# A change to a kernel

A Trainium2 kernel in Tile for eight cores. Each change is traced through the code before it is run; then its result is given, and at the end why.

## The inputs

From the reference program:

~~~python
D_MODEL = 2048
BATCH = 1
SEQ = 256
DEPTH = 2
HEAD_DIM = 128
ATTN_WIDTH = D_MODEL // 2
N_Q_HEADS = ATTN_WIDTH // HEAD_DIM
N_KV_HEADS = N_Q_HEADS // 4
KV_WIDTH = N_KV_HEADS * HEAD_DIM
CONV_WIDTH = D_MODEL // 4
CONV_KERNEL = 31
SGU_WIDTH = D_MODEL // 4
SGU_HEAD_DIM = 128
SGU_HEADS = SGU_WIDTH // SGU_HEAD_DIM
CHUNK = 128
MIX_WIDTH = ATTN_WIDTH + CONV_WIDTH + SGU_WIDTH
IN_WIDTH = ATTN_WIDTH + 2 * KV_WIDTH + 2 * CONV_WIDTH + 2 * SGU_WIDTH
WINDOW = 128
BLOCK = 128
ROPE_THETA = 500000.0
ROT_DIM = HEAD_DIM // 4
D_FF = ((8 * D_MODEL // 3 + 255) // 256) * 256
EPS = 1e-6
kernel_name = "hybrid_parallel_groups_encoder"
_first_inputs = setup_float32
_narrow_inputs = setup_float32
~~~

The reference program's inputs, by name, type and shape, before any split over the cores:

~~~text
x: bfloat16 [1, 256, 2048]
mix_norm_g: bfloat16 [2, 2048]
w_in: bfloat16 [2, 2048, 3584]
sink: bfloat16 [2, 8]
conv_dw_w: bfloat16 [2, 31, 512]
conv_dw_b: bfloat16 [2, 512]
conv_ln_g: bfloat16 [2, 512]
conv_ln_b: bfloat16 [2, 512]
sgu_ln_g: bfloat16 [2, 512]
sgu_ln_b: bfloat16 [2, 512]
sgu_w: bfloat16 [2, 4, 128, 128]
sgu_b: bfloat16 [2, 4, 128]
w_out: bfloat16 [2, 2048, 2048]
ffn_norm_g: bfloat16 [2, 2048]
w_gate: bfloat16 [2, 2048, 5632]
w_up: bfloat16 [2, 2048, 5632]
w_down: bfloat16 [2, 5632, 2048]
final_norm_g: bfloat16 [2048]
~~~

## The kernel

This version passes the check below. Parts that the changes do not touch are left out, as marked.

~~~python
import numpy as np
import ml_dtypes
import concourse.bass as bass
from concourse import mybir
BF = mybir.dt.bfloat16
F32 = mybir.dt.float32
ACT = mybir.ActivationFunctionType
ALU = mybir.AluOpType
AX = mybir.AxisListType
ENG = mybir.EngineType
GROUPS = [list(range(8))]
EPS = 1e-6
SCALE = 1.0 / float(np.sqrt(128.0))
WINDOW = 4
SYNC = mybir.DependencyInfo(mybir.DependencyClass.Sync, mybir.DependencyReason.DATA)
def input_shard_spec():
    c = ("core_a", "core_b", "hbm")
    return {
        "x": (None, None, c),
        "mix_norm_g": (None, c),
        "sink": (None, c),
        "conv_dw_w": (None, None, c),
# ... lines 23 to 56 left out
def kernel(tc, ins, outs):
# ... lines 58 to 67 left out
    V, A, P, T = nc.vector, nc.scalar, nc.gpsimd, nc.tensor
    with tc.sbuf_pool(name="cst", bufs=1) as cst, tc.sbuf_pool(name="wts", bufs=1) as wp, \
# ... lines 70 to 72 left out
        def psum(dt=F32):
            if dt == F32:
                return pp.tile([128, 512], F32, tag="ps", name="ps")
            return pp.tile([128, 1024], BF, tag="ps", name="psb")
        wrm = cst.tile([128, 256], BF, name="wrm")
        V.memset(wrm[:], 0.0)
        hist = []
        def dep(inst, on):
            tc.add_manual_dep(inst.ins, on.ins.name, SYNC, reason="pacing")
        def load(o, i, after=None, window=WINDOW):
            inst = nc.sync.dma_start(out=o, in_=i)
            if window and len(hist) >= window:
                dep(inst, hist[-window])
            if after is not None:
                dep(inst, after)
            hist.append(inst)
            return inst
        def small(o, i):
            return nc.sync.dma_start(out=o, in_=i)
        GA = dict(repeat="R p f -> S p R f")
        A2A = dict(rearrange="R p S f -> S p R f")
        state = {}
        def open_block(stream, bufs, n):
            cm = tc.collective(replica_groups=GROUPS, shared_outs=bufs, sems=n, stream=stream)
            cc = cm.__enter__()
            state.update(cm=cm, cc=cc, i=0)
        def close_block():
            state["cm"].__exit__(None, None, None)
        def send(dst, src, kw=GA):
            cc = state["cc"]
            sem = cc.sems[state["i"]]
            state["i"] += 1
            inc = cc.remote_dma_broadcast_einops(dst, src, remote_sem=sem, **kw)
            cc.wait_inc(sem, inc, acquire=[dst])
        kvall = ap.tile([128, 8, 128], BF, name="kvall")
        bsc = ap.tile([128, 8, 12], F32, name="bsc")
        bss = ap.tile([128, 8, 12], F32, name="bss")
        mixall = ap.tile([128, 2, 8, 256], BF, name="mixall")
        xall = ap.tile([128, 2, 8, 256], BF, name="xall")
        xall2 = ap.tile([128, 2, 8, 256], BF, name="xall2")
        yr0 = ap.tile([128, 8, 256], BF, name="yr0")
        yr1 = [ap.tile([128, 8, 128], BF, name=f"yr1{b}") for b in range(2)]
        allp = [ap.tile([128, 8, 2], F32, name=f"allp{i}") for i in range(3)]
        fall = [xall[:, 0], xall[0:64, 1], mixall[0:64, 0]]
        open_block("L0", [kvall[:], bsc[:], bss[:], mixall[:], xall2[:], allp[0][:], allp[1][:], yr0[:], yr1[0][:], xall[:]], 16)
        identb = cst.tile([128, 128], BF, name="identb")
        g0r = cst.tile([2, 128], BF, name="g0r")
        xd = ins["x"][0].rearrange("(b p) f -> p b f", p=128)
        xown = ap.tile([128, 2, 256], BF, name="xown")
# ... lines 122 to 124 left out
        sgw = cst.tile([128, 2, 128], BF, name="sgw")
        cb = cst.tile([128, 448], BF, name="cb")
        nc.scalar.dma_start(out=sgw[:], in_=ins["sgu_w"].rearrange("l h p q -> p (l h) q"))
        nc.scalar.dma_start(out=cb[:], in_=cb_d[:, :])
        ZG = {"kv": (0, 64), "ag": (64, 192), "s": (192, 256), "u": (256, 320), "q": (320, 448)}
        PIECES = {"k": (0, 32, 1024), "v": (32, 32, 1280), "a": (64, 64, 1536), "g": (128, 64, 2048),
                  "s": (192, 64, 3072), "u": (256, 64, 2560), "q": (320, 128, 0)}
        def load_wz1(t, names, after=None, window=4):
            wd = ins["w_in"][1].rearrange("(R t p) f -> p t R f", t=2, p=128)
            for nm in names:
                o, n, src = PIECES[nm]
                load(wz[1].rearrange("p (R t) f -> p t R f", t=2)[:, t, :, o:o + n], wd[:, t, :, bass.ds(pid_s * n + src, n)], window=window, after=after)
                after = None
        qt = cst.tile([128, 2, 2, 32], F32, name="qt")
        kt = cst.tile([128, 2, 2, 32], F32, name="kt")
        prow = cst.tile([128, 128], BF, name="prow")
        cbr = cst.tile([1, 128], BF, name="cbr")
        slg = cst.tile([128, 2, 64], BF, name="slg")
        slb = cst.tile([128, 2, 64], BF, name="slb")
        sgb = cst.tile([2, 128], BF, name="sgb")
        snk = cst.tile([128, 2], BF, name="snk")
        gfb = cst.tile([128, 256], BF, name="gfb")
        def bcast(t, nm):
            small(t[:].rearrange("p l e -> p (l e)"), ins[nm].rearrange("l e -> (l e)").partition_broadcast(128))
        prow2 = cst.tile([16, 128], BF, name="prow2")
        wz = [None, wp.tile([128, 16, 448], BF, name="wz1")]
        wk = wp.tile([128, 2, 3584], BF, name="wk")
# ... lines 152 to 168 left out
        wo = wp.tile([128, 16, 256], BF, name="wo")
        wgu = {(t, c): wp.tile([128, 2, 1408], BF, name=f"wgu{t}{c}") for t in range(2) for c in range(4)}
        wdn = [wp.tile([128, 2048], BF, name=f"wdn{j}") for j in range(6)]
        def load_wo(l, after=None, window=WINDOW, part=range(4)):
            wod = ins["w_out"][l]
            ps = [(wo[:, 0:4, :], wod[0:512, :], 128), (wo[:, 4:8, :], wod[512:1024, :], 128),
                  (wo[0:64, 8:16, :], wod[1024:1536, :], 64), (wo[64:128, 8:16, :], wod[1536:2048, :], 64)]
            for i in part:
                o, src, p = ps[i]
                load(o, src.rearrange("(k p) f -> p k f", p=p), after=after, window=window)
                after = None
        def load_wgu(l, t, c, after=None, window=WINDOW, part=range(3)):
            gd = ins["w_gate"][l].rearrange("(R t p) f -> p t R f", t=2, p=128)
            ud = ins["w_up"][l].rearrange("(R t p) f -> p t R f", t=2, p=128)
            w, rs = wgu[t, c], slice(2 * c, 2 * c + 2)
            ps = [(w[:, :, 0:704], gd[:, t, rs, :]), (w[:, :, 768:1408], ud[:, t, rs, 0:640]), (w[:, :, 704:768], ud[:, t, rs, 640:704])]
            for i in part:
                load(ps[i][0], ps[i][1], after=after, window=window)
                after = None
        def load_wdn(l, j, after=None):
            n = 128 if j < 5 else 64
            load(wdn[j][0:n, :], ins["w_down"][l][128 * j:128 * j + n, :], after=after)
        onesb = cst.tile([128, 128], BF, name="onesb")
        V.memset(onesb[:], 1.0)
        onesf = cst.tile([128, 128], F32, name="onesf")
        P.memset(onesf[:], 1.0)
        mhalf = cst.tile([128, 2], F32, name="mhalf")
        V.memset(mhalf[:], -0.5)
        dum = cst.tile([128, 2], F32, name="dum")
        V.memset(dum[:], 0.0)
        cpad = cst.tile([128, 288], BF, name="cpad")
        P.memset(cpad[:], 0.0)
        mid = ap.tile([128, 6, 256], BF, name="mid")
        P.memset(mid[64:128, 5, :], 0.0)
        P.memset(wdn[5][64:128, :], 0.0)
        identf = cst.tile([128, 128], F32, name="identf")
        def act_load(f):
            A.activation(out=dum[:, 1:2], in_=dum[:, 0:1], func=f)
        act_load(ACT.Gelu)
        pidt = cst.tile([128, 2, 4], BF, name="pidt")
        V.tensor_copy(out=pidt[:, 0], in_=onesb[:, bass.ds((pid_v // 4) * 4, 4)])
        P.tensor_copy(out=pidt[:, 1], in_=onesb[:, bass.ds((pid_p // 4) * 4, 4)])
        def pow_rstd(v, name):
            r = tp.tile([128, 2], F32, name=name)
            P.tensor_tensor(out=r[:], in0=v, in1=mhalf[:], op=ALU.pow)
            return r
        def half_of(r):
            h = tp.tile([128, 2], F32, name="hr")
            V.tensor_scalar(out=h[:], in0=r[:], scalar1=0.5, scalar2=None, op0=ALU.mult)
            return h
        def scaled_r():
            h = tp.tile([128, 2], F32, name="rq")
            V.tensor_scalar(out=h[:], in0=r_tok[:], scalar1=SCALE, scalar2=None, op0=ALU.mult)
            return h
        def bc(t, shape, axis=2):
            return t.unsqueeze(axis).to_broadcast(shape)
        sq = cst.tile([128, 2, 256], BF, name="sq")
        def warm(n):
            ps = psum()
            for i in range(n):
                T.matmul(ps[:, 0:256], lhsT=wrm[:, 0:128], rhs=wrm[:], start=(i == 0), stop=(i == n - 1))
# ... lines 230 to 235 left out
        g0 = cst.tile([128, 2], F32, name="g0")
        V.tensor_copy(out=g0[:], in_=psg[:, 0:2])
        xk = tp.tile([128, 2, 256], BF, name="xk")
# ... lines 239 to 241 left out
        s0 = tp.tile([128, 2], F32, name="s0")
        for b in range(2):
            A.activation(out=sq[:, b], in_=xown[:, b], func=ACT.Square, accum_out=s0[:, b:b + 1])
        s1 = tp.tile([128, 2], F32, name="s1")
        V.tensor_scalar(out=s1[:], in0=s0[:], scalar1=1.0 / 2048, scalar2=EPS / 8, op0=ALU.mult, op1=ALU.add)
        send(allp[1][:], s1[:])
        xres = ap.tile([128, 2, 256], F32, name="xres")
        xres2 = ap.tile([128, 2, 256], F32, name="xres2")
        A.copy(out=xres[:].rearrange("p t f -> p (t f)"), in_=psx[:, 0:512])
        def z_new():
            return {g: psum() for g in ZG}
        def z_mm(zp, l, g, ts, bs, first, last, rs=range(8)):
            lo, hi = ZG[g]
            n = hi - lo
            seq = [(t, R, b) for R in rs for t in ts for b in bs]
            for i, (t, R, b) in enumerate(seq):
                T.matmul(zp[g][:, b * n:b * n + n], lhsT=xall[:, t, R, 128 * b:128 * b + 128], rhs=wz[l][:, 2 * R + t, lo:hi],
                         start=(first and i == 0), stop=(last and i == len(seq) - 1))
        def scaled_table(tab, nm, eng=V, r=None):
            r = r_tok if r is None else r
            t = tp.tile([128, 2, 2, 32], F32, name=nm)
            eng.tensor_tensor(out=t[:], in0=tab[:], in1=r[:].unsqueeze(1).unsqueeze(3).to_broadcast([128, 2, 2, 32]), op=ALU.mult)
            return t
        def rope(src, dst, tab, nm, rest):
            a = tp.tile([128, 2, 32], F32, name=nm + "a")
            s = tp.tile([128, 2, 32], F32, name=nm + "s")
            V.tensor_tensor(out=s[:, :, 0:16], in0=src[:, :, 16:32], in1=tab[:, 1, :, 0:16], op=ALU.mult)
            V.tensor_tensor(out=s[:, :, 16:32], in0=src[:, :, 0:16], in1=tab[:, 1, :, 16:32], op=ALU.mult)
            V.tensor_tensor(out=a[:], in0=src[:, :, 0:32], in1=tab[:, 0], op=ALU.mult)
            rest()
            return V.tensor_tensor(out=dst, in0=a[:], in1=s[:], op=ALU.add)
        def kv_stage(zp, ktr=None):
            kvs = tp.tile([128, 2, 64], BF, name="kvs")
            z = zp["kv"][:, 0:128].rearrange("p (b f) -> p b f", b=2)
            inst = rope(z, kvs[:, :, 0:32], ktr or scaled_table(kt, "ktr"), "k",
                        lambda: V.tensor_tensor(out=kvs[:, :, 32:64], in0=z[:, :, 32:64], in1=bc(r_tok[:], [128, 2, 32]), op=ALU.mult))
            send(kvall[:], kvs[:].rearrange("p b f -> p (b f)"))
            return inst
        def glu_stage(zp, mid_work=None):
            th = tp.tile([128, 2, 64], F32, name="th")
            z = zp["ag"][:, 0:256].rearrange("p (b f) -> p b f", b=2)
            ar = tp.tile([128, 2, 64], F32, name="ar")
            for b in range(2):
                A.activation(out=th[:, b], in_=z[:, b, 64:128], func=ACT.Tanh, scale=r_half[:, b:b + 1])
            if mid_work:
                mid_work()
            V.tensor_tensor(out=ar[:], in0=z[:, :, 0:64], in1=bc(r_tok[:], [128, 2, 64]), op=ALU.mult)
            cd = tp.tile([128, 2, 64], BF, name="cd")
            V.scalar_tensor_tensor(out=cd[:], in0=th[:], scalar=1.0, in1=ar[:], op0=ALU.add, op1=ALU.mult)
            return cd
        def conv_in(cd):
            ps = psum(BF)
            for b in range(2):
                for d in range(2):
                    T.transpose(ps[64 * d:64 * d + 64, 128 * b:128 * b + 128], cd[:, b], identb[:], tile_position=(0, 64 * d))
            V.tensor_copy(out=cpad[0:64, 15:271], in_=ps[0:64, 0:256])
            V.tensor_copy(out=cpad[64:128, 14:270], in_=ps[64:128, 0:256])
        def conv_taps(l):
            pc = psum()
            for b in range(2):
                T.matmul(pc[:, 64 * b:64 * b + 64], lhsT=onesb[0:1, :], rhs=cbr[0:1, 64 * l:64 * l + 64], start=(b == 0), stop=False)
                for m in range(16):
                    T.matmul(pc[:, 64 * b:64 * b + 64], lhsT=cpad[:, 2 * m + 128 * b:2 * m + 128 * b + 128], rhs=dcv[l][:, m, :],
                             start=False, stop=(b == 1 and m == 15))
            return pc
        def stat_send(src_of, dst, nm):
            bst = tp.tile([128, 2, 6], F32, name="bst" + nm)
            for b in range(2):
                inst = V.bn_stats(out=bst[:, b], in_=src_of(b))
            send(dst[:], bst[:].rearrange("p b s -> p (b s)"))
            return inst
        def gelu_of(zp, dst, o):
            for b in range(2):
                A.activation(out=dst[:, b, o:o + 64], in_=zp["u" if o else "s"][:, 64 * b:64 * b + 64], func=ACT.Gelu, scale=r_tok[:, b:b + 1])
        def q_stage(zp):
            z = zp["q"][:, 0:256].rearrange("p (b f) -> p b f", b=2)
            qb = tp.tile([128, 2, 128], BF, name="qb")
            rope(z, qb[:, :, 0:32], qtr, "q",
                 lambda: V.tensor_tensor(out=qb[:, :, 32:128], in0=z[:, :, 32:128], in1=bc(rq[:], [128, 2, 96]), op=ALU.mult))
            return qb
        def q_trans(qb, eng):
            ps = psum(BF)
            for b in range(2):
                T.transpose(ps[:, 128 * b:128 * b + 128], qb[:, b], identb[:])
            qT = tp.tile([128, 256], BF, name="qT")
            (eng.copy if eng is A else eng.tensor_copy)(out=qT[:], in_=ps[:, 0:256])
            return qT
        def k_stage():
            ks = tp.tile([128, 2, 128], BF, name="ks")
            vs = tp.tile([128, 2, 128], BF, name="vs")
            def kv(pid):
                return kvall[:, bass.ds((pid // 4) * 4, 4), :].rearrange("p s (b f) -> p b s f", b=2)
            V.tensor_copy(out=ks[:].rearrange("p b (s f) -> p b s f", s=4), in_=kv(pid_v)[:, :, :, 0:32])
            P.tensor_copy(out=vs[:].rearrange("p b (s f) -> p b s f", s=4), in_=kv(pid_p)[:, :, :, 32:64])
            return ks, vs
        def k_trans(ks):
            ps = psum(BF)
            for b in range(2):
                T.transpose(ps[:, 128 * b:128 * b + 128], ks[:, b], identb[:])
            kT = tp.tile([128, 256], BF, name="kT")
            V.tensor_copy(out=kT[:], in_=ps[:, 0:256])
            return kT
        def scores(l, qT, kT):
            psc = [psum(), psum()]
            for b in range(2):
                T.matmul(psc[b][:, 0:256], lhsT=identb[:], rhs=masks[b], start=True, stop=False)
                T.matmul(psc[b][:, 256:257], lhsT=identb[:], rhs=snk[:, l:l + 1], start=False, stop=False)
                T.matmul(psc[b][:, 0:256], lhsT=qT[:, 128 * b:128 * b + 128], rhs=kT[:], start=False, stop=True)
            return psc
        def softmax(psc, between):
            nm = tp.tile([128, 2], F32, name="nm")
            pe = tp.tile([128, 2, 258], BF, name="pe")
            den = tp.tile([128, 2], F32, name="den")
            for b in range(2):
                V.tensor_reduce(out=nm[:, b:b + 1], in_=psc[b][:, 0:257], axis=AX.X, op=ALU.max, negate=True)
                A.activation(out=pe[:, b, 0:257], in_=psc[b][:, 0:257], func=ACT.Exp, bias=nm[:, b:b + 1], accum_out=den[:, b:b + 1])
                if b == 0:
                    between()
            return pe, den
        def p_norm(pe, den):
            rd = tp.tile([128, 2], F32, name="rd")
            pn = tp.tile([128, 2, 256], BF, name="pn")
            ppt = [psum(BF), psum(BF)]
            for b in range(2):
                V.reciprocal(out=rd[:, b:b + 1], in_=den[:, b:b + 1])
                V.tensor_scalar(out=pn[:, b, :], in0=pe[:, b, 0:256], scalar1=rd[:, b:b + 1], scalar2=None, op0=ALU.mult)
                for k in range(2):
                    T.transpose(ppt[k][:, 128 * b:128 * b + 128], pn[:, b, 128 * k:128 * k + 128], identb[:])
            return ppt
        def p_evac(ppt):
            pts = tp.tile([128, 2, 256], BF, name="pts")
            V.tensor_copy(out=pts[:, 0], in_=ppt[0][:, 0:256])
            A.copy(out=pts[:, 1], in_=ppt[1][:, 0:256])
            return pts
        def pv(pts, vs):
            po = psum()
            for b in range(2):
                for k in range(2):
                    T.matmul(po[:, 128 * b:128 * b + 128], lhsT=vs[:, k, :], rhs=pts[:, k, 128 * b:128 * b + 128], start=(b == 0 and k == 0), stop=(b == 1 and k == 1))
            mat = tp.tile([128, 256], BF, name="mat")
            for b in range(2):
                c = slice(128 * b, 128 * b + 128)
                inst = A.copy(out=mat[:, c], in_=po[:, c])
                send(mixall[:, 0, :, c], mat[:, c])
            return inst
        def ln_stat(stats, nm):
            mv = tp.tile([128, 2, 2], F32, name="mv" + nm)
            for b in range(2):
                V.bn_aggr(out=mv[:, b, :], in_=stats[:, :, 6 * b:6 * b + 6])
            ve = tp.tile([128, 2], F32, name="ve" + nm)
            V.tensor_scalar(out=ve[:], in0=mv[:, :, 1], scalar1=1.0, scalar2=EPS, op0=ALU.mult, op1=ALU.add)
            return mv, pow_rstd(ve[:], "rs" + nm)
        def ln_apply(dst, src_of, mv, rs):
            for b in range(2):
                V.tensor_scalar(out=dst[:, b], in0=src_of(b), scalar1=mv[:, b, 0:1], scalar2=rs[:, b:b + 1], op0=ALU.subtract, op1=ALU.mult)
        def u_pre(l, guv):
            ug = tp.tile([128, 2, 64], F32, name="ug")
            uc = tp.tile([128, 2, 64], F32, name="uc")
            P.tensor_tensor(out=ug[:], in0=guv[:, :, 64:128], in1=bc(slg[:, l], [128, 2, 64], 1), op=ALU.mult)
            P.tensor_tensor(out=uc[:], in0=guv[:, :, 64:128], in1=bc(csg[:, l], [128, 2, 64], 1), op=ALU.mult)
            return ug, uc
        def sgu_mm(l, vn):
            psp = psum()
            T.matmul(psp[:, 0:128], lhsT=wsT[l][:], rhs=vn[:].rearrange("p b e -> p (b e)"), start=True, stop=True)
            return psp
        def sgu_out(mct, psp, ug, uc):
            st = tp.tile([128, 2, 64], F32, name="st")
            V.tensor_tensor(out=st[:], in0=psp[:, 0:128].rearrange("p (b e) -> p b e", b=2), in1=ug[:], op=ALU.mult)
            V.tensor_tensor(out=mct[:, :, 64:128], in0=st[:], in1=uc[:], op=ALU.add)
        def mc_stage(l, mct):
            pa, pb = psum(BF), psum(BF)
# ... lines 413 to 415 left out
            mcs = tp.tile([128, 256], BF, name="mcs")
            ht = tp.tile([64, 256], BF, name="ht")
            hh = tp.tile([64, 256], BF, name="hh")
            for b in range(2):
                c = slice(128 * b, 128 * b + 128)
                A.activation(out=ht[:, c], in_=pa[0:64, c], func=ACT.Tanh, scale=pTh[0:64, l:l + 1], bias=pTh[0:64, 2 + l:3 + l])
                V.tensor_scalar(out=hh[:, c], in0=pb[0:64, c], scalar1=pTh[0:64, l:l + 1], scalar2=pTh[0:64, 2 + l:3 + l], op0=ALU.mult, op1=ALU.add)
                V.tensor_copy(out=mcs[64:128, c], in_=pb[64:128, c])
                inst = V.scalar_tensor_tensor(out=mcs[0:64, c], in0=ht[:, c], scalar=1.0, in1=hh[:, c], op0=ALU.add, op1=ALU.mult)
                send(mixall[:, 1, :, c], mcs[:, c])
            return inst
        def x_send(ps, xg, gcol, dst, nm):
            xs = tp.tile([128, ps.shape[-1]], BF, name=nm)
            inst = V.scalar_tensor_tensor(out=xs[:], in0=ps, scalar=pT[:, gcol:gcol + 1], in1=xg, op0=ALU.mult, op1=ALU.add)
            send(dst, xs[:])
            return inst
        def sq_part(xr, t, b):
            c = slice(128 * b, 128 * b + 128)
            A.activation(out=sq[:, t, c], in_=xr[:, t, c], func=ACT.Square)
        def mean_part(dst, src):
            return V.tensor_scalar(out=dst, in0=src, scalar1=1.0 / 2048, scalar2=EPS / 8, op0=ALU.mult, op1=ALU.add)
        def sq_send(i, bs):
            ps = psum()
            for b in bs:
                for t in range(2):
                    T.matmul(ps[:, b:b + 1], lhsT=sq[:, t, 128 * b:128 * b + 128], rhs=onesb[:, 0:1],
                             start=(b == bs[0] and t == 0), stop=(b == bs[-1] and t == 1))
            part = tp.tile([128, 2], F32, name="part")
            m = len(bs)
            inst = mean_part(part[:, bs[0]:bs[0] + m], ps[:, bs[0]:bs[0] + m])
            dst = allp[i][:] if m == 2 else allp[i][:, :, 0:1]
            send(dst, part[:, bs[0]:bs[0] + m])
            return inst
        def sumsq(xr, i, bs=(0, 1)):
            for t in range(2):
                if len(bs) == 2:
                    A.activation(out=sq[:, t], in_=xr[:, t], func=ACT.Square)
                else:
                    sq_part(xr, t, bs[0])
            return sq_send(i, bs)
        def stat_recv(i, m=2):
            ss = tp.tile([128, 2], F32, name="ss")
            V.tensor_reduce(out=ss[:, 0:m], in_=allp[i][:, :, 0:m].rearrange("p r b -> p b r"), axis=AX.X, op=ALU.add)
            r = tp.tile([128, 2], F32, name="rx")
            P.tensor_tensor(out=r[:, 0:m], in0=ss[:, 0:m], in1=mhalf[:, 0:m], op=ALU.pow)
            return r
        def r_diag(r):
            dg = tp.tile([128, 2, 128], F32, name="dg")
            for b in range(2):
                V.tensor_scalar(out=dg[:, b, :], in0=identf[:], scalar1=r[:, b:b + 1], scalar2=None, op0=ALU.mult)
            return dg
        def r_bcast(dg):
            ps = psum()
            T.matmul(ps[:, 0:256], lhsT=onesf[:], rhs=dg[:].rearrange("p b f -> p (b f)"), start=True, stop=True)
            rb = tp.tile([128, 256], F32, name="rb")
            V.tensor_copy(out=rb[:], in_=ps[:, 0:256])
            return rb
        def scale_g(xr, gcol):
            xg = tp.tile([128, 2, 256], F32, name="xg")
            for t in range(2):
                P.tensor_scalar(out=xg[:, t], in0=xr[:, t], scalar1=pT[:, gcol + t:gcol + t + 1], scalar2=None, op0=ALU.mult)
            return xg
        ykv = ap.tile([128, 8, 128], BF, name="ykv", tag="ys10")
        yag, ysu, yq = [ap.tile([128, 8, 256], BF, name=n, tag=t) for n, t in (("yag", "ys0"), ("ysu", "fo0"), ("yq", "fo1"))]
        last_evac = [None]
        def z_part(c0, dst_of, view):
            for b in range(2):
                ps = psum()
                for k in range(2):
                    T.matmul(ps[:, 0:512], lhsT=xk[:, k, 128 * b:128 * b + 128], rhs=wk[:, k, c0:c0 + 512], start=(k == 0), stop=(k == 1))
                src = ps[:, 0:512].rearrange(view[0], **view[1])
                if b == 0:
                    V.tensor_copy(out=dst_of(b), in_=src)
                else:
                    last_evac[0] = A.copy(out=dst_of(b), in_=src)
        def z_sum(g, recv, o=0, hook=None):
            lo, hi = ZG[g]
            n = 2 * (hi - lo)
            zp[g] = psum()
            for R in range(8):
                T.matmul(zp[g][:, 0:n], lhsT=identb[:], rhs=recv[:, R, o:o + n], start=(R == 0), stop=(R == 7))
                if hook and R == 4:
                    hook()
        zp = {}
        S64 = ("p (S n) -> p S n", dict(n=64))
        z_part(1024, lambda b: ykv[:, :, 64 * b:64 * b + 64].rearrange("p S (w n) -> p w S n", w=2), ("p (w S n) -> p w S n", dict(w=2, n=32)))
        send(yr1[0][:], ykv[:], A2A)
        for i in range(2):
            z_part(512 * i, lambda b: yq[:, 4 * i:4 * i + 4, 128 * b:128 * b + 128], ("p (S n) -> p S n", dict(n=128)))
        send(xall[:, 0], yq[:], A2A)
        for i in range(2):
            z_part(3072 - 512 * i, lambda b: ysu[:, :, 128 * i + 64 * b:128 * i + 64 * b + 64], S64)
        send(xall[:, 1], ysu[:], A2A)
        r_tok = stat_recv(1)
        rsw = cst.tile([128, 2], F32, name="rsw")
        for i in range(2):
            if i:
                V.tensor_reduce(out=rsw[:], in_=sgw[:], axis=AX.X, op=ALU.add)
            z_part(1536 + 512 * i, lambda b: yag[:, :, 128 * b + 64 * i:128 * b + 64 * i + 64], S64)
        send(yr0[:], yag[:], A2A)
        z_sum("kv", yr1[0])
        ps = psum(BF)
        T.transpose(ps[:, 0:128], prow[:], identb[:])
        taps = cst.tile([128, 64], F32, name="taps")
        A.copy(out=taps[:], in_=ps[:, 0:64])
        dcv = [cst.tile([128, 16, 64], BF, name=f"dcv{l}") for l in range(2)]
        def make_dcv(l, eng):
            eng.tensor_tensor(out=dcv[l][:], in0=cb[:, 0:64].unsqueeze(1).to_broadcast([128, 16, 64]),
                              in1=taps[:, 32 * l:16 + 32 * l].unsqueeze(2).to_broadcast([128, 16, 64]), op=ALU.mult)
        P.tensor_copy(out=identf[:], in_=identb[:])
        masks = [cb[:, 192:448], cb[:, 64:320]]
        r_half = half_of(r_tok)
        ktr = scaled_table(kt, "ktr")
        bcast(slb, "sgu_ln_b")
        bcast(slg, "sgu_ln_g")
        gate = kv_stage(zp, ktr)
        make_dcv(0, P)
        load_wo(0, after=gate, window=3)
        load_wgu(0, 0, 0, window=3)
        rq = scaled_r()
        qtr = scaled_table(qt, "qtr", V, rq)
        z_sum("q", xall[:, 0])
        qb = q_stage(zp)
        guv = tp.tile([128, 2, 128], F32, name="guv")
        z_sum("s", xall[:, 1])
        gelu_of(zp, guv, 0)
        stat_send(lambda b: guv[:, b, 0:64], bss, "s")
        z_sum("u", xall[:, 1], 128)
        gelu_of(zp, guv, 64)
        wsT = []
        csg = cst.tile([128, 2, 64], F32, name="csg")
        sgbT = cst.tile([128, 2], F32, name="sgbT")
        pT = cst.tile([128, 16], F32, name="pT")
        pTh = cst.tile([128, 4], F32, name="pTh")
        def param_trans():
            ps = psum(BF)
            for l in range(2):
                T.transpose(ps[:, 128 * l:128 * l + 128], sgw[:, l, :], identb[:])
            T.transpose(ps[:, 256:258], sgb[:], identb[0:2, 0:2])
            T.transpose(ps[:, 272:288], prow2[:], identb[0:16, 0:16])
            return ps
        def param_evac(ps):
            for l in range(2):
                w = cst.tile([128, 128], BF, name=f"wsT{l}")
                A.copy(out=w[:], in_=ps[:, 128 * l:128 * l + 128])
                wsT.append(w)
            A.copy(out=sgbT[:], in_=ps[:, 256:258])
            A.copy(out=pT[:], in_=ps[:, 272:288])
            P.tensor_scalar(out=pTh[:], in0=pT[:, 6:10], scalar1=0.5, scalar2=None, op0=ALU.mult)
        def csg_make():
            for l in range(2):
                P.tensor_scalar(out=csg[:, l], in0=slb[:, l], scalar1=rsw[:, l:l + 1], scalar2=sgbT[:, l:l + 1], op0=ALU.mult, op1=ALU.add)
        qT = q_trans(qb, V)
        agr = yr0[:].rearrange("p R (b w f) -> p R b w f", b=2, w=2)
        for i in (1, 0):
            zp["ag"[i]] = ps = psum()
            for R in range(8):
                T.matmul(ps[:, 0:128], lhsT=identb[:], rhs=agr[:, R, :, i], start=(R == 0), stop=(R == 7))
        th = tp.tile([128, 2, 64], F32, name="th")
        za, zg = [zp[n][:, 0:128].rearrange("p (b f) -> p b f", b=2) for n in "ag"]
        for b in range(2):
            A.activation(out=th[:, b], in_=zg[:, b], func=ACT.Tanh, scale=r_half[:, b:b + 1])
        act_load(ACT.Exp)
        ks, vs = k_stage()
        ar = tp.tile([128, 2, 64], F32, name="ar")
        V.tensor_tensor(out=ar[:], in0=za, in1=bc(r_tok[:], [128, 2, 64]), op=ALU.mult)
        cd = tp.tile([128, 2, 64], BF, name="cd")
        V.scalar_tensor_tensor(out=cd[:], in0=th[:], scalar=1.0, in1=ar[:], op0=ALU.add, op1=ALU.mult)
        kT = k_trans(ks)
        conv_in(cd)
        pst = param_trans()
        param_evac(pst)
        csg_make()
        for l in range(2):
            psc = scores(l, qT, kT)
            ug, uc = u_pre(l, guv)
            pe, den = softmax(psc, lambda: conv_in(cd) if l else None)
            pc = conv_taps(l)
            mvs, rss = ln_stat(bss, "s")
            vn = tp.tile([128, 2, 64], BF, name="vn")
            mct = tp.tile([128, 2, 128], BF, name="mct")
            ppt = p_norm(pe, den)
            stat_send(lambda b: pc[:, 64 * b:64 * b + 64], bsc, "c")
            pts = p_evac(ppt)
            load_wgu(l, 0, 1, after=pv(pts, vs), part=(0,))
            ln_apply(vn, lambda b: guv[:, b, 0:64], mvs, rss)
            psp = sgu_mm(l, vn)
            mvc, rsc = ln_stat(bsc, "c")
            cen = tp.tile([128, 2, 64], BF, name="cen")
            V.tensor_tensor(out=cen[:], in0=pc[:, 0:128].rearrange("p (b f) -> p b f", b=2), in1=bc(mvc[:, :, 0], [128, 2, 64]), op=ALU.subtract)
            warm(10)
            sgu_out(mct, psp, ug, uc)
            for b in range(2):
                V.tensor_scalar(out=mct[:, b, 0:64], in0=cen[:, b], scalar1=rsc[:, b:b + 1], scalar2=None, op0=ALU.mult)
            load_wgu(l, 0, 1, after=mc_stage(l, mct), part=(1, 2))
            xg = scale_g(xres, 2 + 2 * l)
            pxo = [(psum(), psum()), psum()]
            h0, h1 = 0, 1
            def w_out_mm(half, t, c, first, last):
                dst = pxo[1][:, c] if t else pxo[0][c.start // 128][:, 0:128]
                for R in range(8):
                    T.matmul(dst, lhsT=wo[:, 8 * half + R, 128 * t:128 * t + 128], rhs=mixall[:, half, R, c],
                             start=(first and R == 0), stop=(last and R == 7))
            b0, b1, b01 = slice(0, 128), slice(128, 256), slice(0, 256)
            gc = 2 + 2 * l
            w_out_mm(h0, 0, b0, True, False)
            w_out_mm(h0, 1, b0, True, False)
            w_out_mm(h0, 0, b1, True, False)
            w_out_mm(h0, 1, b1, False, False)
            w_out_mm(h1, 0, b0, False, True)
            w_out_mm(h1, 0, b1, False, True)
            x_send(pxo[0][0][:, 0:128], xg[:, 0, b0], gc, xall2[:, 0, :, b0], "xs0")
            x_send(pxo[0][1][:, 0:128], xg[:, 0, b1], gc, xall2[:, 0, :, b1], "xs2")
            w_out_mm(h1, 1, b01, False, True)
            for b in range(2):
                V.tensor_tensor(out=xres2[:, 0, 128 * b:128 * b + 128], in0=pxo[0][b][:, 0:128], in1=xres[:, 0, 128 * b:128 * b + 128], op=ALU.add)
            gate = x_send(pxo[1][:, b01], xg[:, 1], gc + 1, xall2[:, 1], "xs1")
            load_wgu(l, 0, 2, after=gate)
            load_wgu(l, 0, 3)
            for c in range(4):
                load_wgu(l, 1, c)
            for j in range(6):
                load_wdn(l, j)
            V.tensor_tensor(out=xres2[:, 1], in0=pxo[1][:, 0:256], in1=xres[:, 1], op=ALU.add)
            if l == 0:
                make_dcv(1, P)
                small(gfb[:], ins["final_norm_g"][:].partition_broadcast(128))
            pgu = [psum() for _ in range(6)]
            def gu_mm(t, R, j, c=(0, 256)):
                f, e = (t == 0 and R == 0 and c[0] == 0), (t == 1 and R == 7)
                w = wgu[t, R // 2]
                x = xall2[:, t, R, c[0]:c[1]]
                if j < 5:
                    T.matmul(pgu[j][:, c[0]:c[1]], lhsT=w[:, R % 2, 128 * j:128 * j + 128], rhs=x, start=f, stop=False)
                    T.matmul(pgu[j][:, 256 + c[0]:256 + c[1]], lhsT=w[:, R % 2, 768 + 128 * j:896 + 128 * j], rhs=x, start=False, stop=e)
                else:
                    T.matmul(pgu[j][:, c[0]:c[1]], lhsT=w[:, R % 2, 640:768], rhs=x, start=f, stop=e)
# ... lines 653 to 668 left out
            def mid_out():
                if pend:
                    j, n, tg, uu = pend.pop()
                    V.scalar_tensor_tensor(out=mid[0:n, j, :], in0=tg[0:n, :], scalar=1.0, in1=uu[0:n, :], op0=ALU.add, op1=ALU.mult)
# ... lines 673 to 675 left out
            for j in (0, 1, 2, 5, 3, 4):
# ... lines 677 to 679 left out
                hg = tp.tile([128, 256], F32, name="hg", bufs=2)
                V.scalar_tensor_tensor(out=hg[0:n, :], in0=pgu[j][0:n, 0:256], scalar=0.5, in1=r_bc[0:n, :], op0=ALU.mult, op1=ALU.mult)
                tg = tp.tile([128, 256], F32, name="tg", bufs=2)
                A.activation(out=tg[0:n, :], in_=hg[0:n, :], func=ACT.Tanh)
                uu = tp.tile([128, 256], F32, name="uu", bufs=2)
# ... lines 685 to 698 left out
            JO = (0, 1, 2, 5, 3, 4)
            cnt = [0]
            def evac(dst, src):
                cnt[0] += 1
                return A.copy(out=dst, in_=src) if cnt[0] % 2 else V.tensor_copy(out=dst, in_=src)
            def down(t, c0, n, ys, lead=1, between=None, fine=False):
                per = 512 // n
                groups = list(range(8 // per))
                while groups:
# ... lines 708 to 719 left out
                    for g, ps in zip(gs, pss):
                        inst = evac(ys[:, g * per:(g + 1) * per, :], ps[:, 0:n * per].rearrange("p (a f) -> p a f", a=per))
                    if between and groups:
                        between()
                        between = None
                return inst
            def down_tok(c0, groups, ys, between=()):
                between = list(between)
                for Rs in groups:
                    ps = psum()
# ... lines 730 to 736 left out
                    inst = evac(ys[:, Rs[0]:Rs[0] + m, :], ps[:, 0:128 * m].rearrange("p (a f) -> p a f", a=m))
                    if between:
                        between.pop(0)()
                return inst
            def ysum(yr, n):
                ps = psum()
                for R in range(8):
                    T.matmul(ps[:, 0:n], lhsT=identb[:], rhs=yr[:, R, :], start=(R == 0), stop=(R == 7))
                return ps
            ys0 = ap.tile([128, 8, 256], BF, name="ys0", tag="ys0")
            ys1 = [ap.tile([128, 8, 128], BF, name=f"ys1{b}") for b in range(2)]
            if l == 0:
                gate = down(0, 0, 256, ys0, lead=2)
                load_wz1(1, "kvsu", gate)
                send(yr0[:], ys0[:], A2A)
                down(1, 0, 128, ys1[0])
                send(yr1[0][:], ys1[0][:], A2A)
                p0 = ysum(yr0, 256)
                load_wz1(1, "a", x_send(p0[:, 0:256], xg[:, 0], 0, xall[:, 0], "xs0"))
                V.tensor_tensor(out=xres[:, 0], in0=p0[:, 0:256], in1=xres2[:, 0], op=ALU.add)
                down(1, 128, 128, ys1[1], fine=True)
                send(yr1[1][:], ys1[1][:], A2A)
                p1 = ysum(yr1[0], 128)
                zp = z_new()
                load_wz1(1, "q", x_send(p1[:, 0:128], xg[:, 1, 0:128], 1, xall[:, 1, :, 0:128], "xs1"))
                V.tensor_tensor(out=xres[:, 1, 0:128], in0=p1[:, 0:128], in1=xres2[:, 1, 0:128], op=ALU.add)
                z_mm(zp, 1, "kv", (0,), (0, 1), True, False)
                z_mm(zp, 1, "q", (0,), (0, 1), True, False)
                p1 = ysum(yr1[1], 128)
                x_send(p1[:, 0:128], xg[:, 1, 128:256], 1, xall[:, 1, :, 128:256], "xs2")
                V.tensor_tensor(out=xres[:, 1, 128:256], in0=p1[:, 0:128], in1=xres2[:, 1, 128:256], op=ALU.add)
                z_mm(zp, 1, "ag", (0,), (0, 1), True, False)
                gate = sumsq(xres, 1)
                load_wz1(1, "g", gate)
                z_mm(zp, 1, "s", (0,), (0, 1), True, False)
                z_mm(zp, 1, "u", (0,), (0, 1), True, False)
                z_mm(zp, 1, "kv", (1,), (0, 1), False, True)
                z_mm(zp, 1, "s", (1,), (0, 1), False, True)
                z_mm(zp, 1, "u", (1,), (0, 1), False, True)
                r_tok = stat_recv(1)
                r_half = half_of(r_tok)
                rq = scaled_r()
                qtr = scaled_table(qt, "qtr", P, rq)
                gate = kv_stage(zp)
                load_wo(1, after=gate, window=3)
                load_wgu(1, 0, 0, window=3)
                guv = tp.tile([128, 2, 128], F32, name="guv")
                gelu_of(zp, guv, 0)
                stat_send(lambda b: guv[:, b, 0:64], bss, "s")
                gelu_of(zp, guv, 64)
                act_load(ACT.Exp)
                z_mm(zp, 1, "q", (1,), (0, 1), False, True)
                qb = q_stage(zp)
                z_mm(zp, 1, "ag", (1,), (0, 1), False, True)
                qT = q_trans(qb, A)
                ks, vs = k_stage()
                kvo = []
                cd = glu_stage(zp, lambda: kvo.append(k_trans(ks)))
                kT = kvo[0]
            else:
                CH = [slice(0, 128), slice(128, 192), slice(192, 256)]
                fot = ["fo0", "fo1", "ys0"]
                def final_sum(i, yr):
                    n = CH[i].stop - CH[i].start
                    p = ysum(yr, 2 * n)
                    V.tensor_tensor(out=xres[:, :, CH[i]], in0=p[:, 0:2 * n].rearrange("p (t f) -> p t f", t=2), in1=xres2[:, :, CH[i]], op=ALU.add)
                def final_send(i):
                    n = CH[i].stop - CH[i].start
# ... lines 805 to 808 left out
                    part = tp.tile([128, 1], F32, name=f"fpart{i}")
                    A.activation(out=sq[0:n, 0, :], in_=pts[0][0:n, 0:256], func=ACT.Square, accum_out=part[0:n, :])
                    fx = tp.tile([128, 256], BF, name="fx", bufs=2)
                    inst = V.tensor_tensor(out=fx[0:n, :], in0=pts[1][0:n, 0:256], in1=gfb[0:n, :], op=ALU.mult)
                    pm = tp.tile([128, 1], F32, name=f"fpm{i}")
                    V.tensor_scalar(out=pm[0:n, :], in0=part[0:n, :], scalar1=1.0 / 2048, scalar2=EPS / 8, op0=ALU.mult, op1=ALU.add)
                    send(allp[i][0:n, :, 0:1], pm[0:n, :])
                    send(fall[i], fx[0:n, :])
                    return inst
                def final_stat(i):
                    n = CH[i].stop - CH[i].start
                    ss = tp.tile([128, 1], F32, name="fss")
                    V.tensor_reduce(out=ss[0:n, :], in_=allp[i][0:n, :, 0:1].rearrange("p r b -> p b r"), axis=AX.X, op=ALU.add)
                    r = tp.tile([128, 1], F32, name=f"frx{i}")
                    P.tensor_tensor(out=r[0:n, :], in0=ss[0:n, :], in1=mhalf[0:n, 0:1], op=ALU.pow)
                    return r
                def scale_out(i, r):
                    n = CH[i].stop - CH[i].start
                    fo = ap.tile([128, 8, 256], BF, name=f"fo{i}", tag=fot[i])
                    A.activation(out=fo[0:n, 6:8], in_=fall[i][:, 6:8], func=ACT.Copy, scale=r[0:n, :])
                    for a, e in ((0, 3), (3, 6)):
                        V.tensor_scalar(out=fo[0:n, a:e], in0=fall[i][:, a:e], scalar1=r[0:n, :], scalar2=None, op0=ALU.mult)
                    return fo
                def store_out(i, fo, after=None, last=False):
                    n = CH[i].stop - CH[i].start
                    od = out[0][CH[i], :]
                    for a, e in ((0, 3), (3, 8)):
                        q = nc.scalar if last and a else nc.sync
                        inst = q.dma_start(out=od[:, 256 * a:256 * e], in_=fo[0:n, a:e].rearrange("p r f -> p (r f)"))
                        if after is not None:
                            dep(inst, after)
                down(0, 0, 128, ys0[:, :, 0:128], lead=2)
# ... lines 841 to 845 left out
                def mid_a():
                    final_send(0)
                    final_sum(1, yr1[0])
# ... lines 849 to 859 left out
~~~

## The check

Each version is built for the chip and then run in the instruction-level simulator with its race detector on. The run must end, and the outputs must be finite and agree with the reference within bounds. A version can fail by a data race, a semaphore race, a deadlock, NaN or inf, wrong values, a read of memory that it has not written, or a refusal by the build. The simulator fills memory that was never written with NaN and refuses most reads of bytes that still belong to an earlier tile. Tile gives a tile its slot at its first write; tiles of one tag take their slots in the order in which the code first writes them, while other ready work may be reordered; a deadlock over slots is found when the kernel is built.

## Change 1, to the kernel above

~~~diff
--- before.py
+++ after.py
@@ -208,10 +208,6 @@
         pidt = cst.tile([128, 2, 4], BF, name="pidt")
         V.tensor_copy(out=pidt[:, 0], in_=onesb[:, bass.ds((pid_v // 4) * 4, 4)])
         P.tensor_copy(out=pidt[:, 1], in_=onesb[:, bass.ds((pid_p // 4) * 4, 4)])
-        def pow_rstd(v, name):
-            r = tp.tile([128, 2], F32, name=name)
-            P.tensor_tensor(out=r[:], in0=v, in1=mhalf[:], op=ALU.pow)
-            return r
         def half_of(r):
             h = tp.tile([128, 2], F32, name="hr")
             V.tensor_scalar(out=h[:], in0=r[:], scalar1=0.5, scalar2=None, op0=ALU.mult)
@@ -289,13 +285,14 @@
             cd = tp.tile([128, 2, 64], BF, name="cd")
             V.scalar_tensor_tensor(out=cd[:], in0=th[:], scalar=1.0, in1=ar[:], op0=ALU.add, op1=ALU.mult)
             return cd
-        def conv_in(cd):
+        def conv_in(cd, eng):
             ps = psum(BF)
             for b in range(2):
                 for d in range(2):
                     T.transpose(ps[64 * d:64 * d + 64, 128 * b:128 * b + 128], cd[:, b], identb[:], tile_position=(0, 64 * d))
-            V.tensor_copy(out=cpad[0:64, 15:271], in_=ps[0:64, 0:256])
-            V.tensor_copy(out=cpad[64:128, 14:270], in_=ps[64:128, 0:256])
+            cp = eng.copy if eng is A else eng.tensor_copy
+            cp(out=cpad[0:64, 15:271], in_=ps[0:64, 0:256])
+            cp(out=cpad[64:128, 14:270], in_=ps[64:128, 0:256])
         def conv_taps(l):
             pc = psum()
             for b in range(2):
@@ -348,15 +345,13 @@
                 T.matmul(psc[b][:, 256:257], lhsT=identb[:], rhs=snk[:, l:l + 1], start=False, stop=False)
                 T.matmul(psc[b][:, 0:256], lhsT=qT[:, 128 * b:128 * b + 128], rhs=kT[:], start=False, stop=True)
             return psc
-        def softmax(psc, between):
+        def softmax(psc):
             nm = tp.tile([128, 2], F32, name="nm")
             pe = tp.tile([128, 2, 258], BF, name="pe")
             den = tp.tile([128, 2], F32, name="den")
             for b in range(2):
                 V.tensor_reduce(out=nm[:, b:b + 1], in_=psc[b][:, 0:257], axis=AX.X, op=ALU.max, negate=True)
                 A.activation(out=pe[:, b, 0:257], in_=psc[b][:, 0:257], func=ACT.Exp, bias=nm[:, b:b + 1], accum_out=den[:, b:b + 1])
-                if b == 0:
-                    between()
             return pe, den
         def p_norm(pe, den):
             rd = tp.tile([128, 2], F32, name="rd")
@@ -388,9 +383,9 @@
             mv = tp.tile([128, 2, 2], F32, name="mv" + nm)
             for b in range(2):
                 V.bn_aggr(out=mv[:, b, :], in_=stats[:, :, 6 * b:6 * b + 6])
-            ve = tp.tile([128, 2], F32, name="ve" + nm)
-            V.tensor_scalar(out=ve[:], in0=mv[:, :, 1], scalar1=1.0, scalar2=EPS, op0=ALU.mult, op1=ALU.add)
-            return mv, pow_rstd(ve[:], "rs" + nm)
+            r = tp.tile([128, 2], F32, name="rs" + nm)
+            P.tensor_scalar(out=r[:], in0=mv[:, :, 1], scalar1=EPS, scalar2=-0.5, op0=ALU.add, op1=ALU.pow)
+            return mv, r
         def ln_apply(dst, src_of, mv, rs):
             for b in range(2):
                 V.tensor_scalar(out=dst[:, b], in0=src_of(b), scalar1=mv[:, b, 0:1], scalar2=rs[:, b:b + 1], op0=ALU.subtract, op1=ALU.mult)
@@ -531,7 +526,7 @@
         gate = kv_stage(zp, ktr)
         make_dcv(0, P)
         load_wo(0, after=gate, window=3)
-        load_wgu(0, 0, 0, window=3)
+        load_wgu(0, 0, 0, window=3, part=(0,))
         rq = scaled_r()
         qtr = scaled_table(qt, "qtr", V, rq)
         z_sum("q", xall[:, 0])
@@ -579,23 +574,25 @@
         ks, vs = k_stage()
         ar = tp.tile([128, 2, 64], F32, name="ar")
         V.tensor_tensor(out=ar[:], in0=za, in1=bc(r_tok[:], [128, 2, 64]), op=ALU.mult)
+        kT = k_trans(ks)
         cd = tp.tile([128, 2, 64], BF, name="cd")
         V.scalar_tensor_tensor(out=cd[:], in0=th[:], scalar=1.0, in1=ar[:], op0=ALU.add, op1=ALU.mult)
-        kT = k_trans(ks)
-        conv_in(cd)
         pst = param_trans()
+        conv_in(cd, V)
         param_evac(pst)
         csg_make()
         for l in range(2):
             psc = scores(l, qT, kT)
-            ug, uc = u_pre(l, guv)
-            pe, den = softmax(psc, lambda: conv_in(cd) if l else None)
+            pe, den = softmax(psc)
             pc = conv_taps(l)
             mvs, rss = ln_stat(bss, "s")
+            if l == 0:
+                csg_make()
+            ug, uc = u_pre(l, guv)
             vn = tp.tile([128, 2, 64], BF, name="vn")
             mct = tp.tile([128, 2, 128], BF, name="mct")
             ppt = p_norm(pe, den)
-            stat_send(lambda b: pc[:, 64 * b:64 * b + 64], bsc, "c")
+            load_wgu(l, 0, 0, after=stat_send(lambda b: pc[:, 64 * b:64 * b + 64], bsc, "c"), part=(1, 2))
             pts = p_evac(ppt)
             load_wgu(l, 0, 1, after=pv(pts, vs), part=(0,))
             ln_apply(vn, lambda b: guv[:, b, 0:64], mvs, rss)
@@ -758,7 +755,7 @@
                 send(yr1[1][:], ys1[1][:], A2A)
                 p1 = ysum(yr1[0], 128)
                 zp = z_new()
-                load_wz1(1, "q", x_send(p1[:, 0:128], xg[:, 1, 0:128], 1, xall[:, 1, :, 0:128], "xs1"))
+                load_wz1(1, "g", x_send(p1[:, 0:128], xg[:, 1, 0:128], 1, xall[:, 1, :, 0:128], "xs1"))
                 V.tensor_tensor(out=xres[:, 1, 0:128], in0=p1[:, 0:128], in1=xres2[:, 1, 0:128], op=ALU.add)
                 z_mm(zp, 1, "kv", (0,), (0, 1), True, False)
                 z_mm(zp, 1, "q", (0,), (0, 1), True, False)
@@ -767,7 +764,7 @@
                 V.tensor_tensor(out=xres[:, 1, 128:256], in0=p1[:, 0:128], in1=xres2[:, 1, 128:256], op=ALU.add)
                 z_mm(zp, 1, "ag", (0,), (0, 1), True, False)
                 gate = sumsq(xres, 1)
-                load_wz1(1, "g", gate)
+                load_wz1(1, "q", gate)
                 z_mm(zp, 1, "s", (0,), (0, 1), True, False)
                 z_mm(zp, 1, "u", (0,), (0, 1), True, False)
                 z_mm(zp, 1, "kv", (1,), (0, 1), False, True)
@@ -779,20 +776,27 @@
                 qtr = scaled_table(qt, "qtr", P, rq)
                 gate = kv_stage(zp)
                 load_wo(1, after=gate, window=3)
-                load_wgu(1, 0, 0, window=3)
+                load_wgu(1, 0, 0, window=3, part=(0,))
                 guv = tp.tile([128, 2, 128], F32, name="guv")
                 gelu_of(zp, guv, 0)
                 stat_send(lambda b: guv[:, b, 0:64], bss, "s")
                 gelu_of(zp, guv, 64)
+                z_mm(zp, 1, "ag", (1,), (0, 1), False, True)
+                th = tp.tile([128, 2, 64], F32, name="th")
+                z = zp["ag"][:, 0:256].rearrange("p (b f) -> p b f", b=2)
+                for b in range(2):
+                    A.activation(out=th[:, b], in_=z[:, b, 64:128], func=ACT.Tanh, scale=r_half[:, b:b + 1])
                 act_load(ACT.Exp)
+                ar = tp.tile([128, 2, 64], F32, name="ar")
+                V.tensor_tensor(out=ar[:], in0=z[:, :, 0:64], in1=bc(r_tok[:], [128, 2, 64]), op=ALU.mult)
+                cd = tp.tile([128, 2, 64], BF, name="cd")
+                V.scalar_tensor_tensor(out=cd[:], in0=th[:], scalar=1.0, in1=ar[:], op0=ALU.add, op1=ALU.mult)
                 z_mm(zp, 1, "q", (1,), (0, 1), False, True)
+                ks, vs = k_stage()
                 qb = q_stage(zp)
-                z_mm(zp, 1, "ag", (1,), (0, 1), False, True)
-                qT = q_trans(qb, A)
-                ks, vs = k_stage()
-                kvo = []
-                cd = glu_stage(zp, lambda: kvo.append(k_trans(ks)))
-                kT = kvo[0]
+                conv_in(cd, A)
+                kT = k_trans(ks)
+                qT = q_trans(qb, V)
             else:
                 CH = [slice(0, 128), slice(128, 192), slice(192, 256)]
                 fot = ["fo0", "fo1", "ys0"]
~~~

### Trace

1. The hunks, in order.
 - `pow_rstd` is deleted.
 - `conv_in(cd, eng)` evacuates its PSUM tile to `cpad` with Scalar or Vector.
 - `softmax(psc)` loses `between`, which held the second `conv_in`.
 - `ln_stat` drops tile `ve` and computes `rs` by one Pool `tensor_scalar` with add and pow.
 - `load_wgu(0, 0, 0, ...)` keeps part 0 only.
 - Before the loop, `k_trans` moves ahead of `cd`, and `param_trans` ahead of `conv_in`.
 - In the loop, `u_pre` moves later, a second `csg_make()` appears for l = 0, and parts 1 and 2 of `wgu[0, 0]` load after `stat_send`.
 - At the end of l = 0, the "q" and "g" pieces of `load_wz1` swap.
 - `load_wgu(1, 0, 0, ...)` keeps part 0. `glu_stage` is inlined as `th`, `ar`, `cd`. `conv_in(cd, A)`, `k_trans` and `q_trans(qb, V)` close the block.

2. Removed names. `pow_rstd` had one printed caller, in `ln_stat`, which is replaced. `softmax` has one printed call and it is updated. `conv_in` is called twice in the new text, as `conv_in(cd, V)` and `conv_in(cd, A)`. `glu_stage` remains defined without a printed caller. `mhalf` stays defined and is still read in `stat_recv` and `final_stat`. Left-out ranges might hold other callers; nothing printed shows one.

3. The new Pool instruction: `P.tensor_scalar(out=r[:], in0=mv[:, :, 1], scalar1=EPS, scalar2=-0.5, op0=ALU.add, op1=ALU.pow)`. Are its operands legal? `mv` is an SBUF tile [128, 2, 2] in fp32, so `in0` is [128, 2] with a step of two elements. The output is [128, 2] fp32 in SBUF. The Trainium skill says GpSimd cannot access PSUM, and neither operand is there. Pool already runs pow in `stat_recv` and a two-operation `tensor_scalar` in `csg_make`. The value is (var + EPS) ** -0.5, the same formula as the former multiply by 1, add EPS and pow. A variance is not negative, so the base is positive. `bn_aggr` on Vector writes both halves of `mv` first; Tile makes the cross-engine wait from the tracked read.

4. `conv_in` on Scalar. `cp(out=cpad[0:64, 15:271], in_=ps[0:64, 0:256])` becomes `A.copy`. The Trainium skill lets ScalarE read PSUM at any dtype on an element-aligned address; the bf16 SBUF write at column 15 is byte 30, a multiple of 2. The second copy starts at partition 64 on both sides and at byte 28. Widths are 256 on all sides. The zero margins of `cpad` stay: columns 0 to 14 and 271 up on the lower half, 0 to 13 and 270 up on the upper.

5. Does layer 1 still get its own `cpad`? Formerly `conv_in(cd)` ran inside `softmax` when l was 1. Now `conv_in(cd, A)` runs at the end of l = 0, with the `cd` made three statements earlier. The readers of layer 0 are the matmuls of `conv_taps(0)`, traced much earlier, so the write waits for them as a WAR. The next reader is `conv_taps(1)`, traced after. For layer 0, `conv_in(cd, V)` precedes `conv_taps(0)`. Each layer therefore convolves its own data.

6. `csg_make()` runs twice for layer 0: the context line before the loop remains and a second call stands under `if l == 0:`. Does the repeat corrupt anything? It writes `csg[:, l]` for both l from `slb`, `rsw` and `sgbT`, none of which changes between. It accumulates nothing, so both runs give the same bytes. Its name is not rebound; `csg` is one `cst` tile. `u_pre(l, guv)` reads after both. The cost is only two extra Pool operations.

7. `wgu[0, 0]` split. Layer 0: part 0 fills 0:704 of each row, then within the loop parts 1 and 2 fill 768:1408 and 704:768. Together they cover 0 to 1408. `gu_mm` comes later in the same trip. For layer 1, `load_wgu(1, 0, 0, window=3, part=(0,))` is traced after layer 0's `gu_mm`, and the trip l = 1 calls `load_wgu(l, 0, 0, ...)` with l = 1 for the others. No piece is missing or from the wrong layer. `after` is the value of `stat_send`, which returns the last `V.bn_stats`; `dep` takes its `.ins`, as it does for other Vector instructions.

8. Can that gate form a cycle on the Sync queue? The DMA waits for `bn_stats` on `pc`, which waits for `conv_taps` and so for `cpad`, `dcv` and `cbr`. In layer 1 that chain reaches `cd`, then `z_mm(zp, 1, "ag", (1,), ...)`, then the a and g loads, all issued earlier on the queue. None needs a load behind the gate. The window edge goes to `hist[-4]`, also earlier.

9. The swap of "q" and "g". After it, `z_mm(zp, 1, "q", (0,), (0, 1), True, False)` stands before `load_wz1(1, "q", gate)`. Does this read columns 320:448 of `wz1` before they are loaded? The first parameter of `load_wz1` is `t`, not the layer: the target is `[:, t, :, o:o + n]` of `(R t)`, so this call fills rows 2R + 1. `z_mm` with `ts=(0,)` reads rows `2 * R + t` = 0, 2, ..., 14. The rows with t = 0 are loaded in left-out lines that the diff does not touch. The old text confirms the reading: `z_mm` "ag" with `(0,)` stood before the "g" load. The t = 1 reads follow: "ag" `(1,)` comes after "a" and "g", and "q" `(1,)` after "q". The suspicion falls on that row index.

10. Inlined GLU. `z = zp["ag"][:, 0:256]` as [128, 2, 128] repeats `glu_stage`: Tanh of 64:128 with `r_half`, the product of 0:64 with `r_tok`, then (th + 1) * ar. The group's last matmul, `stop` at the end of `z_mm` `(1,)`, is traced before the Tanh. `th`, `ar` and `cd` reuse names whose layer 0 readers, the last being `conv_in(cd, V)`, come earlier. The old layer 0 `cd` has no later reader now.

11. PSUM slots at the end of l = 0. The first writes run kv, q, second `p1`, ag, the `sumsq` tile, s, u, then conv, kT, qT tiles. By the conv tile, `kv_stage` has read kv, and `gelu_of` has read s and u. Scalar's tanh and Vector's `ar` read ag before conv's transposes can start, since these need `cd`. The `q_stage` reads wait on Vector behind `k_stage` only. Thus each wait for a slot looks back to readers already traced; the later tiles `psc`, `pc`, `ppt` and `po` follow with one tile fewer than before inside `softmax`. The bank count is left out, but demand at a time does not rise above the unchanged stretch up to u.

12. Pre-loop order: `param_trans` writes its tile, then `conv_in`, then `param_evac` reads `pst`. One extra tile stays open over `conv_in`; its readers on Scalar and the Vector copies of `conv_in` do not need each other. `wsT` and `pT` are filled before `sgu_mm` and `x_send`.

13. Sends. The order `kv_stage`, `stat_send` "s", then in the loop "c", two in `pv`, two in `mc_stage` is unchanged, so `state["i"]` gives each send the same semaphore. The `kvall` reads in `k_stage` come after its `wait_inc` with `acquire`.

14. Weighing. No fault was found. The riskiest new access is the t = 1 reads of `wz1` after the q/g swap; the index `2 * R + t` and the load order close it. Next is the Pool add-pow form, which rests on legal SBUF fp32 operands. The duplicated `csg_make()` is idempotent. The forecast is that the version passes; the remaining doubt is a hidden caller of a removed name or signature.

Verdict before the run: it passes the check (chance of passing: 90 in 100).

### Result

The version was refused by the build.

~~~text
AssertionError: tensor_scalar on nc.gpsimd: op0=add and op1=pow must each be one of bypass, add, subtract, mult, max, min, is_equal, is_gt, is_ge, is_le, is_lt, the Pool engine's TENSOR_SCALAR op set (neuron-cc: NCC_IXCG966 "Instruction engine check failed (Pool)"; a bit-vector op pair is a Vector-engine-only form there, NCC_IBIR766). not_equal and the bit-vector ops run on nc.vector.tensor_scalar; divide, pow, mod and abs_max on neither engine's tensor_scalar
~~~

## Trying a fix

The message refuses a `tensor_scalar` on `nc.gpsimd` whose `op0` is add and `op1` is pow. The only printed line with that pair is the one change 1 put into `ln_stat`, `P.tensor_scalar(out=r[:], in0=mv[:, :, 1], scalar1=EPS, scalar2=-0.5, op0=ALU.add, op1=ALU.pow)`. The listed op set holds add but not pow, and pow is on neither engine's `tensor_scalar`, so a move to Vector cannot cure it. Step 3 took the pow of `stat_recv` as precedent, but that is `P.tensor_tensor`; `csg_make` uses only mult and add. The repair can add `EPS` in a legal form and then raise to -0.5 by `tensor_tensor` with `mhalf`. Keeping both on Pool keeps the change's aim of taking this work off Vector. The other printed Pool `tensor_scalar` calls use mult or add, and every other printed pow is a `tensor_tensor`.

~~~diff
--- before.py
+++ after.py
@@ -385,5 +385,7 @@
                 V.bn_aggr(out=mv[:, b, :], in_=stats[:, :, 6 * b:6 * b + 6])
             r = tp.tile([128, 2], F32, name="rs" + nm)
-            P.tensor_scalar(out=r[:], in0=mv[:, :, 1], scalar1=EPS, scalar2=-0.5, op0=ALU.add, op1=ALU.pow)
+            ve = tp.tile([128, 2], F32, name="ve" + nm)
+            P.tensor_scalar(out=ve[:], in0=mv[:, :, 1], scalar1=EPS, scalar2=None, op0=ALU.add)
+            P.tensor_tensor(out=r[:], in0=ve[:], in1=mhalf[:], op=ALU.pow)
             return mv, r
         def ln_apply(dst, src_of, mv, rs):
~~~

Add alone is in the permitted set, and the pow has the operand shapes and dtype of `stat_recv`. Tile orders the second Pool instruction after the first through `ve`, and the values equal the former ones. The `ve` tiles existed before, so space is not raised above the passing kernel. What remains is a fault that the refusal hid, in the new PSUM order, the split loads or a left-out caller; the trace found none, so a pass is likely. Chance of passing: 89 in 100.

The patched version passed the check.

The run confirms that the build accepts the add and the pow as two Pool instructions and that the whole patched version passes in the simulator; it was not run on a chip. The patch cures the fault. It gives up the single fused instruction and the saved `ve` tile, but keeps the work off Vector. The add could also run on Vector, as it did before the change.

## Why change 1 failed

The deciding rule comes from the build's message, which lists the operations that a Pool `tensor_scalar` accepts. Before the change `ln_stat` was protected by its form: the add was a Vector `tensor_scalar`, and the power in `pow_rstd` was a Pool `tensor_tensor` that took its exponent from the tile `mhalf`.

On a chip. The build refuses this version, so no program exists and nothing reaches a chip.

The trace in hindsight. Step 3 went wrong. It asked whether the operands are legal and tested memory, dtype and shape, then let "Pool already runs pow in `stat_recv` and a two-operation `tensor_scalar` in `csg_make`" stand for the pair. Neither shows pow inside a `tensor_scalar`.

The kernel as printed before the change gave a hint: every printed pow in it, in `pow_rstd`, `stat_recv` and `final_stat`, is a `tensor_tensor` against `mhalf`, a tile filled with -0.5, or a slice of it, though the exponent is a constant and a scalar form would need no tile. That suggests the restriction without proving it.

Step 14 ranked this form second and said it "rests on legal SBUF fp32 operands", leaving the operation unchecked. Step 11 closed the slots without a count, on demand compared with an earlier stretch; the patched version keeps that reordering and passed. Step 11 also says that the `q_stage` reads wait on Vector "behind `k_stage` only", but the Vector writes of `ar` and `cd` stand before them in the code too; nothing turns on it. Step 5 also miscounts: the write of `cd` stands four statements before `conv_in(cd, A)`, not three; nothing turns on it.

To carry over. When a change folds operations into one Pool `tensor_scalar`, check each `op0` and `op1` against what that instruction form accepts on that engine; `pow` accepted by `tensor_tensor` does not carry over to `tensor_scalar`.
